# A change to a kernel

A Trainium2 kernel in raw Bass. Each change is traced through the code before it is run; then its result is given, and at the end why.

## The inputs

From the reference program:

~~~python
D_MODEL = 1024
BATCH = 1
SEQ = 256
DEPTH = 1
EPS = 1e-6
GDN_HEADS = 4
GDN_DK = 128
GDN_DV = 128
CONV_K = 4
CHUNK = 64
SWA_HEADS = 8
SWA_DH = 64
DILATED_BRANCHES = ((128, 1), (512, 4), (2048, 16))
SWA_BLOCK = 128
REL_BUCKETS = 32
REL_MAX_DIST = 2048
N_EXPERTS = 32
TOP_K = 4
D_FF = D_MODEL
SWIGLU_LIMIT = 7.0
SWIGLU_ALPHA = 1.702
MOE_BLOCK = 256
IN_WIDTHS = (GDN_HEADS * GDN_DK, GDN_HEADS * GDN_DK, GDN_HEADS * GDN_DV, GDN_HEADS * GDN_DV,
             GDN_HEADS, GDN_HEADS, SWA_HEADS * SWA_DH, SWA_HEADS * SWA_DH, SWA_HEADS * SWA_DH)
IN_DIM = sum(IN_WIDTHS)
CONV_DIM = 2 * GDN_HEADS * GDN_DK + GDN_HEADS * GDN_DV
MIX_WIDTH = GDN_HEADS * GDN_DV + SWA_HEADS * SWA_DH
kernel_name = 'hymba_gdn_dilated_swa_moe'
_drawn_inputs = setup_inputs
def setup_inputs(seed: int = 0) -> dict:
    key = jax.random.key(seed)
    ks = jax.random.split(key, 18)
    f32 = jnp.float32
    L = DEPTH
    nrm = jax.random.normal
    dt = jnp.exp(jax.random.uniform(ks[5], (L, GDN_HEADS), f32, math.log(1e-3), math.log(1e-1)))
    return {
        'x': nrm(ks[0], (BATCH, SEQ, D_MODEL), f32),
        'norm1_w': 1.0 + 0.05 * nrm(ks[1], (L, D_MODEL), f32),
        'w_in': nrm(ks[2], (L, D_MODEL, IN_DIM), f32) * D_MODEL ** -0.5,
        'conv_w': nrm(ks[3], (L, CONV_K, CONV_DIM), f32) * CONV_K ** -0.5,
        'a_log': jnp.log(jax.random.uniform(ks[4], (L, GDN_HEADS), f32, 1.0, 16.0)),
        'dt_bias': dt + jnp.log(-jnp.expm1(-dt)),
        'gdn_norm_w': 1.0 + 0.05 * nrm(ks[6], (L, GDN_DV), f32),
        'q_norm_w': 1.0 + 0.05 * nrm(ks[7], (L, SWA_DH), f32),
        'k_norm_w': 1.0 + 0.05 * nrm(ks[8], (L, SWA_DH), f32),
        'rel_bias': 0.5 * nrm(ks[9], (REL_BUCKETS, SWA_HEADS), f32),
        'w_out': nrm(ks[10], (L, MIX_WIDTH, D_MODEL), f32) * MIX_WIDTH ** -0.5,
        'norm2_w': 1.0 + 0.05 * nrm(ks[11], (L, D_MODEL), f32),
        'w_router': nrm(ks[12], (L, D_MODEL, N_EXPERTS), f32) * D_MODEL ** -0.5,
        'b_router': 0.01 * nrm(ks[13], (L, N_EXPERTS), f32),
        'w_gate_up': nrm(ks[14], (L, N_EXPERTS, D_MODEL, 2 * D_FF), f32) * D_MODEL ** -0.5,
        'b_gate_up': 0.01 * nrm(ks[15], (L, N_EXPERTS, 2 * D_FF), f32),
        'w_down': nrm(ks[16], (L, N_EXPERTS, D_FF, D_MODEL), f32) * D_FF ** -0.5,
        'b_down': 0.01 * nrm(ks[17], (L, N_EXPERTS, D_MODEL), f32),
    }
def setup_inputs(seed=0):
    import zlib
    import numpy as np
    out = dict(_drawn_inputs(seed))
    spreads = {}
    factors = {'k_norm_w': 4.171, 'b_gate_up': 8.0, 'b_down': 8.0}
    for name, (base, spread) in spreads.items():
        noise = np.random.default_rng([zlib.crc32(name.encode()), seed]).standard_normal(out[name].shape)
        drawn = base * np.exp(spread * noise) if base else spread * noise
        out[name] = __import__('jax').numpy.asarray(drawn.astype(out[name].dtype))
    for name, factor in factors.items():
        out[name] = (out[name] * factor).astype(out[name].dtype)
    return out
~~~

## The kernel

This version passes the check below. Parts that the changes do not touch are left out, as marked.

~~~python
import math
from contextlib import ExitStack
import concourse.bass as bass
import numpy as np
from concourse import mybir
ALU = mybir.AluOpType
ACT = mybir.ActivationFunctionType
AX_X = mybir.AxisListType.X
F32 = mybir.dt.float32
I32 = mybir.dt.int32
U32 = mybir.dt.uint32
P = 128
EPS = 1e-6
HG, DK = 4, 128
HS, DH = 8, 64
CONV_K = 4
BRANCHES = ((128, 1), (512, 4), (2048, 16))
REL_BUCKETS, REL_MAX_DIST = 32, 2048
N_EXP, TOP_K = 32, 4
LIMIT, ALPHA = 7.0, 1.702
FINE_BLOCKS = 10
LATE_BLOCKS, LAST_ORDER = 20, 24
SLOTS = 64
MASKED = -1e30
FAR = 1e30
ABSENT = 1024.0
LOWEST = 3e38
def distance_table(seq):
# ... lines 29 to 34 left out
    held = sum(((dist % dil == 0) & (dist <= window)).astype(np.int32) for window, dil in BRANCHES)
    held = np.where(dist < 0, 0, held)
# ... lines 37 to 65 left out
GDN_SEQ = [(t, s) for kind, t, s in ORDER if kind == "gdn"]
# ... lines 67 to 70 left out
class Tally:
    def __init__(self, eng, sem):
        self.eng, self.sem, self.n = eng, sem, 0
    def mark(self, ins):
        ins.then_inc(self.sem, 1)
        self.n += 1
    def step(self, ins):
        self.mark(ins)
        self.eng.wait_ge(self.sem, self.n)
def hybrid_layer(nc, x, norm1_w, w_in, conv_w, a_log, dt_bias, gdn_norm_w, q_norm_w, k_norm_w,
                 rel_bias, w_out, norm2_w, w_router, b_router, w_gate_up, b_gate_up, w_down,
                 b_down, dist_table, out):
    S, D = x.shape[1], x.shape[2]
    T = S // P
    KT = D // P
# ... lines 86 to 92 left out
    with ExitStack() as ctx:
        def sb(name, shape, dt=F32):
            return ctx.enter_context(nc.sbuf_tensor(name, shape, dt))
        def sem(name):
            return ctx.enter_context(nc.semaphore(name))
        SLOT = 2048
        ZPAD, ZSWA, MATS = 12 * (S + 4), 3 * T * 512, 6 * 512
        store = sb("store", [P, 4 * SLOT + ZPAD + ZSWA + MATS + 12 * SLOT])
        REST = 4 * SLOT + ZPAD + ZSWA + MATS
        END = REST + 8 * SLOT
# ... lines 103 to 111 stand in the diff
        zpad = store[:, 4 * SLOT:4 * SLOT + ZPAD].rearrange("p (c s) -> p c s", c=12)
        conv = flow[:, 2 * T * D + 2 * SLOT:].rearrange("p (c s) -> p c s", c=12)
# ... lines 114 to 118 left out
        ident = sb("ident", [P, P])
        ones = sb("ones", [P, P])
        ucum = sb("ucum", [P, P])
        ustr = sb("ustr", [P, P])
        m_in, m_out, m_tri = (gate[:, 1, P * i:P * (i + 1)] for i in range(3))
        iota_p = sb("iota_p", [P, P])
# ... lines 125 to 135 left out
        w2p = sb("w2p", [P, KT])
        nrm = sb("nrm", [P, 8, 32])
        rel = sb("rel", [REL_BUCKETS + 1, HS])
# ... lines 139 to 145 stand in the diff
        junk = bias[:].rearrange("p h s -> p (h s)").rearrange("p (t d) -> p t d", t=T)
# ... lines 147 to 153 stand in the diff
                    G=a1m[:, 2 * t], H=a1m[:, 2 * t + 1], I=zswa[:, t], V=zswa[:, 2 + t])
# ... lines 155 to 161 left out
        pad, xgT, gt, up, sg, actT = (cv[:, m] for m in range(6))
        qk = qkT[:].rearrange("p a b s -> p (a b s)").rearrange("p (m n) -> p m n", n=512)
        actT_last, SGT_last = pad, xgT[:, 0:S]
        yb = qk[:, 0]
        wr = yb[:, 0:KT * N_EXP].rearrange("p (k e) -> p k e", e=N_EXP)
        bdn = store[:, REST - 1024:REST - 512]
# ... lines 168 to 174 stand in the diff
        GB = qk[:, 2, 256 + T * MAXB:256 + 2 * T * MAXB].rearrange("p (t b) -> p t b", t=T)
# ... lines 176 to 182 left out
        mask = [r3[:, 384 + 32 * t:416 + 32 * t] for t in range(T)]
        rm = [RM[:, t, 0:N_EXP] for t in range(T)]
# ... lines 185 to 190 left out
        more, end, beg, cnt, extra_at = (col[0:N_EXP, c:c + 1] for c in (24, 25, 26, 27, 28))
        minus_one = col[0:N_EXP, 3:4]
        within, beyond = (tables[:, 192 + P * i:192 + P * (i + 1)] for i in range(2))
        win_of, jump = r3[:, 448:480], r3[:, 480:512]
        at = [left[t][:, 0:N_EXP] for t in range(T)]
        pos4 = nrm[:, 7, 8:16]
        bank = [ctx.enter_context(nc.psum_tensor(f"bank{i}", [P, 512], F32)) for i in range(8)]
        swa_s = [bank[5], bank[6]]
        fd_dram = nc.dram_tensor("bias_by_distance", [HS, P, TW], F32, kind="Internal").ap()
        ld_x = [sem(f"ld_x{t}") for t in range(T)]
        ld_nrows, ld_w2p, ld_ba, ld_small, ld_rel = (
            sem(n) for n in ("ld_nrows", "ld_w2p", "ld_ba", "ld_small", "ld_rel"))
        ld_win = [sem(f"ld_win{i}") for i in range(4)]
        ld_wout, ld_wr, ld_moe = sem("ld_wout"), sem("ld_wr"), sem("ld_moe")
        ld_tile = [sem(f"ld_tile{i}") for i in range(6)]
        ld_extra = sem("ld_extra")
        ld_end = [sem(f"ld_end{i}") for i in range(3)]
        st_dist, ld_bias, st_out = sem("st_dist"), sem("ld_bias"), sem("st_out")
        consts, rel_one = sem("consts"), sem("rel_one")
        dve_step, act_step, pool_step = sem("dve_step"), sem("act_step"), sem("pool_step")
        w12_psum, w12_ready, wr_ready = sem("w12_psum"), sem("w12_ready"), sem("wr_ready")
        x_sq, diag_ready, xT_psum, xnT_ready = sem("x_sq"), sem("diag_ready"), sem("xT_psum"), sem("xnT_ready")
        dist_psum, dist_ready, cw_ready = (sem(n) for n in ("dist_psum", "dist_ready", "cw_ready"))
        z_psum, z_evac, ba_psum = sem("z_psum"), sem("z_evac"), sem("ba_psum")
        ba_fold = sem("ba_fold")
        dec_dve, dec_act, g_ready, ug_ready = sem("dec_dve"), sem("dec_act"), sem("g_ready"), sem("ug_ready")
        gc_psum, gcrow_psum, gap_ready, e_ready = (
            sem(n) for n in ("gc_psum", "gcrow_psum", "gap_ready", "e_ready"))
        swa_sq, swa_ss, swa_root, swa_normed = sem("swa_sq"), sem("swa_ss"), sem("swa_root"), sem("swa_normed")
        qkT_psum = sem("qkT_psum")
        conv_ready, silu_ready, gsilu = sem("conv_ready"), sem("silu_ready"), sem("gsilu")
        l2_sq, l2_psum, l2_root, l2_done = sem("l2_sq"), sem("l2_psum"), sem("l2_root"), sem("l2_done")
# ... lines 223 to 230 stand in the diff
            sem(n) for n in ("cnt_psum", "nb_ready", "end_psum", "rank_psum", "rt_psum", "rt_ready", "tab_psum",
                             "tab_ready"))
        w_used = sem("w_used")
        wgu_used, wdn_used = sem("wgu_used"), sem("wdn_used")
        g_min, sig_ready, act_ready, actT_psum, actT_ready = (
            sem(n) for n in ("g_min", "sig_ready", "act_ready", "actT_psum", "actT_ready"))
        nbl_psum, rmT_ready, gT_made = sem("nbl_psum"), sem("rmT_ready"), sem("gT_made")
        S_ready, SG_ready, oh_ready, SGT_psum, SGT_ready = (
# ... lines 239 to 247 stand in the diff
        PIECES = [512, 0, 1024, C_SWA, C_SWA + 512, C_SWA + 1024, C_GATE]
        CONV_AT = {1: 4, 2: 6, 3: 0, 4: 2, 5: 8, 6: 10}
# ... lines 250 to 258 left out
        def piece(j):
            at = slot_at(2 * (j % 4))
            return store[:, at:at + 2 * SLOT].rearrange("p (k n) -> p k n", n=512)
        def heads(ap, h=HG):
            return ap.rearrange("p (h n) -> p h n", h=h)
        def wide(cols, n):
            return cols.unsqueeze(2).to_broadcast([cols.shape[0], cols.shape[1], n])
# ... lines 266 to 273 stand in the diff
                src = w_gate_up[0][e_ap, half * 4 * P:(half + 1) * 4 * P, :]
                return src.rearrange("a (p m i) n -> p m (a i n)", p=P, m=2)[:, m]
            half = tile - 4
            src = w_down[0][e_ap, half * 4 * P:(half + 1) * 4 * P, :]
# ... lines 278 to 280 left out
        def expert_half(e_ap, half):
            src = w_gate_up[0][e_ap, half * 4 * P:(half + 1) * 4 * P, :]
# ... lines 283 to 286 left out
        def _(sp):
            sp.dma_start(hx[:, 0, :], x[0, 0:P, :]).then_inc(ld_x[0], 16)
            sp.dma_start(hx[:, 1, :], x[0, P:2 * P, :]).then_inc(ld_x[1], 16)
            sp.dma_start(dtab, dist_table).then_inc(ld_rel, 16)
            sp.dma_start(cw_rows, conv_w[0].rearrange("i (c p) -> (i c) p", p=P)).then_inc(ld_rel, 16)
            for j, c0 in enumerate(PIECES):
# ... lines 293 to 295 left out
                if j == 3:
                    sp.wait_ge(dist_ready, 1)
                    sp.dma_start(fd_dram, fdist.unsqueeze(1).to_broadcast([HS, P, TW])).then_inc(st_dist, 16)
# ... lines 299 to 328 left out
            sp.wait_ge(h_psum, 2 * T)
# ... lines 330 to 387 left out
            dst, src = [tile_dst(i, odd) for i in range(2)], [expert_tile(bass.ds(e_last, 1), 4 + i) for i in range(2)]
# ... lines 389 to 447 left out
        def _(act):
# ... lines 449 to 456 left out
            xs = Tally(act, x_sq)
            for t in range(T):
                act.wait_ge(ld_x[t], 16)
                st.step(act.activation(junk[:, t, :], hx[:, t, :], ACT.Square, accum_out=nrm[:, 0, t:t + 1]))
                xs.mark(act.activation(nrm[:, 1, t:t + 1], nrm[:, 0, t:t + 1], ACT.Sqrt, bias=col[:, 0:1],
                                       scale=1.0 / D))
# ... lines 463 to 475 left out
            def evac(u):
                act.wait_ge(z_psum, {1: 1, 0: 2}.get(u, u + 1))
                src = bank[z_bank(u)]
# ... lines 479 to 488 left out
            def flip(u):
# ... lines 490 to 492 left out
                z.mark(act.activation(qkT[:, a, :, t * P:(t + 1) * P],
                                      heads(bank[z_bank(f"f{u}")][:]), ACT.Copy,
                                      scale=col[:, 17 + a:18 + a]))
# ... lines 496 to 540 left out
            for u in range(4):
                act.wait_ge(l2_psum, u + 1)
                q = u >= 2
                st.mark(act.activation(a1m[:, u], bank[L2_BANK[u]][:], ACT.Ln, bias=col[:, 1:2] if q else col[:, 0:1],
                                       scale=float(DK) if q else 1.0))
            act.wait_ge(act_step, st.n)
            for u in range(4):
                lr.mark(act.activation(a1m[:, u], a1m[:, u], ACT.Exp, scale=-0.5))
            evac(6)
# ... lines 550 to 560 stand in the diff
                if t:
                    act.wait_ge(lg_psum, t)
                hl.mark(act.copy(hnT[:, 0:4], heads(bank[2 * t][:])))
            def h_sums(t):
                square_half(t, 0)
                st.step(act.activation(nrm[:, 0, 4 + t:5 + t], nrm[:, 0, 2 * t:2 * t + 1], ACT.Identity,
                                       bias=col[:, 0:1], scale=1.0 / D))
                h_left(t)
# ... lines 569 to 574 stand in the diff
            def fetch_table(func):
                st.step(act.activation(nrm[:, 0, 8:9], col[:, 2:3], func))
            for kind, a, s in ORDER:
# ... lines 578 to 588 left out
                elif kind == "gdn":
# ... lines 590 to 597 left out
                    elif s in ACT_STAGES:
                        act.wait_ge(gdn_psum, PE_DONE[a, s])
                        dst = {3: "E", 4: "N", 5: "E", 7: "N", 8: "E", 9: "N"}[s]
# ... lines 601 to 610 left out
                elif kind == "T":
                    act.wait_ge(pt_psum, a + 1)
                    if a >= 2:
                        act.wait_ge(o_psum, a - 1)
# ... lines 615 to 624 stand in the diff
                act.wait_ge(g_min, b + 1)
                act.activation(sg, gt, ACT.Sigmoid, scale=ALPHA).then_inc(sig_ready, 1)
            def evacuate(b):
                act.wait_ge(SGT_psum, b + 1)
                act.copy(SGT, bank[7][:, 0:S]).then_inc(SGT_ready, 1)
# ... lines 630 to 635 left out
            def output(b, src):
                act.wait_ge(wdn_used, 2 * b + 2)
                act.copy(yb, src[:]).then_inc(y_ready, 1)
            def expert_block(b):
                gated(b)
                evacuate(b)
                window(b + 1)
                output(b, bank[7])
            act.wait_ge(pad_ready, 1)
            act.wait_ge(win_ready, 1)
            with act.Fori(0, FINE_BLOCKS // 2) as pair:
                for i in range(2):
                    gated(2 * pair + i)
                    evacuate(2 * pair + i)
                    act.wait_ge(xs_ready, 2 * pair + (2 * i + 2))
# ... lines 651 to 658 left out
            act.wait_ge(xs_ready, 16)
# ... lines 660 to 667 left out
            act.copy(SGT_last, bank[6][:, 0:S]).then_inc(SGT_ready, 1)
            output(two_less, bank[7])
            output(two_less + 1, bank[5])
            for t in range(T):
                act.wait_ge(acc_done, 2 * t + 2)
                act.copy(hx[:, t, 512:D], bank[2 * t + 1][:]).then_inc(out_right, 1)
                act.wait_ge(out_right, t + 1)
                act.dma_start(out[0, t * P:(t + 1) * P, 512:D], hx[:, t, 512:D]).then_inc(st_right, 16)
        @block.vector
        def _(dve):
# ... lines 678 to 714 left out
            cr, l2 = Tally(dve, conv_ready), Tally(dve, l2_done)
            def convolve(u):
                dve.wait_ge(z_evac, evacuated(u))
                pair = (CONV_AT[u], CONV_AT[u] + 1)
# ... lines 719 to 776 left out
            sr = Tally(dve, S_ready)
            def h_add(t):
                for hf in range(2):
                    dve.wait_ge(h_psum, 2 * t + hf + 1)
                    v = hx[:, t, hf * 512:(hf + 1) * 512]
                    hr.mark(dve.tensor_tensor(v, bank[H_BANK[2 * t + hf]][:], v, ALU.add))
            def h_right(t):
                dve.wait_ge(hT_psum, 2 * t + 2)
                hrt.mark(dve.tensor_copy(hnT[:, 4:8], heads(bank[2 * t + 1][:])))
            def router(t):
                dve.wait_ge(h_sq, t + 1)
# ... lines 788 to 795 left out
                mr.mark(dve.tensor_scalar(mask[t], left[t][:, 0:N_EXP], 1e38, None, ALU.is_gt))
                st.mark(dve.tensor_scalar(gone[t], left[t][:, 0:N_EXP], 1e38, -ABSENT, ALU.is_gt, ALU.mult))
# ... lines 798 to 807 stand in the diff
                st.step(dve.reduce_sum(nrm[:, 7, 2 + t:3 + t], share[t], AX_X))
                st.step(dve.reciprocal(nrm[:, 7, 4 + t:5 + t], nrm[:, 7, 2 + t:3 + t]))
                st.mark(dve.tensor_scalar(gates[t], share[t], nrm[:, 7, 4 + t:5 + t], None, ALU.mult))
            n_exp = 0
            for kind, a, s in ORDER:
# ... lines 813 to 849 left out
                if kind == "gdn":
# ... lines 851 to 861 left out
                        st.step(dve.tensor_copy(m["D"], X[:]))
# ... lines 863 to 867 left out
                        st.step(dve.tensor_copy(m["D"], Y[:]))
# ... lines 869 to 874 left out
                        gdn.mark(dve.tensor_copy(m["D"], Y[:]))
                    elif s == "K":
                        st.step(dve.tensor_tensor(heads(m["I"]), heads(Y[:]), wide(gd[:, 10, t], P), ALU.mult))
# ... lines 878 to 885 left out
                            st.mark(dve.tensor_tensor(heads(m["I"]), heads(Y[:]), wide(gd[:, 8, t], P), ALU.mult))
# ... lines 887 to 892 left out
                            gdn.mark(dve.tensor_copy(m["D"], X[:]))
                        else:
                            st.step(dve.tensor_tensor(heads(m["F"]), heads(Y[:]), wide(gd[:, 7, t], P), ALU.mult))
                            gdn.mark(dve.tensor_tensor(m["D"], X[:], m["F"], ALU.add))
# ... lines 897 to 899 left out
                    elif s == "N":
                        dve.wait_ge(gdn_act, ACT_DONE[t, "N"])
                        dve.wait_ge(gsilu, 1)
                        st.step(dve.reciprocal(nrm[:, 6, 4 * t:4 * t + 4], nrm[:, 6, 4 * t:4 * t + 4]))
                        st.step(dve.tensor_tensor(heads(m["D"]), heads(m["D"]), wide(nrm[:, 6, 4 * t:4 * t + 4], P),
                                                  ALU.mult))
                        gdn.mark(dve.tensor_tensor(m["D"], m["D"], gate[:, t], ALU.mult))
# ... lines 907 to 944 left out
            dve.tensor_copy(oh_cur, oh4[:, 0:1].to_broadcast([P, SLOTS])).then_inc(oh_ready, 1)
# ... lines 946 to 955 left out
            dve.wait_ge(xgT_psum, 1)
# ... lines 957 to 972 stand in the diff
                st.step(f(1))
            both(lambda t: dve.scalar_tensor_tensor(out=at[t], in0=rm[t], scalar=float(SLOTS), in1=jump,
                                                    op0=ALU.is_ge, op1=ALU.mult))
            both(lambda t: dve.tensor_tensor(at[t], at[t], rm[t], ALU.add))
            both(lambda t: dve.scalar_tensor_tensor(out=at[t], in0=at[t], scalar=-1.0, in1=win_of, op0=ALU.mult,
                                                    op1=ALU.subtract))
# ... lines 979 to 1002 stand in the diff
                                            RM[:, t, bass.ds(b, 1)], GB[:, t, bass.ds(b, 1)],
                                            ALU.is_equal, ALU.mult)
                ins.then_inc(SG_ready, 1)
                dve.wait_ge(wgu_used, 4 * b + 4)
                dve.tensor_scalar(gt, bank[4][:], LIMIT, None, ALU.min).then_inc(g_min, 1)
                dve.tensor_scalar(up, bank[5][:], LIMIT, -LIMIT, ALU.min, ALU.max).then_inc(up_step, 1)
                dve.wait_ge(up_step, 2 * b + 1)
                dve.wait_ge(g_min, b + 1)
                dve.scalar_tensor_tensor(out=up, in0=up, scalar=1.0, in1=gt, op0=ALU.add,
                                         op1=ALU.mult).then_inc(up_step, 1)
                if not last:
                    dve.tensor_copy(oh_cur, oh4[:, bass.ds(b + 1, 1)].to_broadcast([P, SLOTS])
                                    ).then_inc(oh_ready, 1)
                dve.wait_ge(up_step, 2 * b + 2)
# ... lines 1017 to 1032 stand in the diff
                                        gates[t].unsqueeze(1).to_broadcast([P, 4, N_EXP])))
            nb = Tally(dve, nb_ready)
            st.step(dve.tensor_scalar(more, cnt, float(SLOTS), None, ALU.is_gt))
            for j in range(2, S // SLOTS):
# ... lines 1037 to 1044 stand in the diff
            st.step(dve.tensor_scalar(oh, iota_b[:], beg, None, ALU.is_ge))
            st.step(dve.scalar_tensor_tensor(out=oh, in0=iota_b[:], scalar=end, in1=oh, op0=ALU.is_lt,
# ... lines 1047 to 1064 left out
                "p (t b) -> p t b", t=T)[:, :, more_b]))
# ... lines 1066 to 1074 stand in the diff
            expert_block(two_less + 1, last=True)
            for t in range(T):
                dve.wait_ge(acc_done, 2 * t + 1)
                dve.tensor_copy(hx[:, t, 0:512], bank[2 * t][:]).then_inc(out_left, 1)
        @block.tensor
        def _(pe):
# ... lines 1081 to 1114 left out
            def unit(u, ks=range(KT), cs=(0, 1)):
                if ks[0] or cs[0]:
                    dst = bank[z_bank(u)]
                elif u in LATE_UNITS:
                    take_shared(("z", u, None))
                    dst = bank[z_bank(u)]
                else:
                    dst = ring_bank(u)
# ... lines 1123 to 1129 left out
                j, half = divmod(u - 1, 2)
# ... lines 1131 to 1190 left out
            def project(i, ks):
                t, hf = divmod(i, 2)
                for k in ks:
                    lhsT = mix_gdn[:, k] if k < HG else mix_swa[:, k - HG]
# ... lines 1195 to 1211 stand in the diff
                pe.wait_ge(h_ready, i + 1)
# ... lines 1213 to 1216 left out
            def logits(t, half):
# ... lines 1218 to 1221 left out
                pe.wait_ge(hT_right if half else hT_left, t + 1)
                for k in range(4 * half, 4 * half + 4):
                    ins = mm(bank[4][:, 32 * t:32 * t + N_EXP], hnT[:, k], wr[:, k, :],
                             start=k == 0, stop=k == KT - 1)
                if half:
# ... lines 1227 to 1236 stand in the diff
                    c = (k % 4) * P + (k // 4) * SLOTS
                    ins = mm(bank[6][:, c:c + SLOTS], h_rows(t, k), SEL[:, t, :], start=(t, k) == (0, 0),
                             stop=t == T - 1, skip_group_check=True)
                return ins
            for kind, a, s in ORDER:
# ... lines 1242 to 1262 left out
                if kind == "f":
                    pe.wait_ge(swa_normed, a + 1)
                    dst = ring_bank(f"f{a}")
# ... lines 1266 to 1287 left out
                if kind == "gdn":
                    t, m = a, MAT[a]
                    X, Y, Z = bank[2 * t], bank[2 * t + 1], bank[4]
                    at = GDN_SEQ.index((t, s))
                    before = [q for q in GDN_SEQ[:at] if q[0] == t]
                    if before:
                        pe.wait_ge(gdn_dve, DVE_DONE[before[-1]])
# ... lines 1295 to 1359 left out
                if kind == "S":
# ... lines 1361 to 1363 left out
                    for i in range(2 if g >= 2 else 4):
                        r = i % 2
                        pair, qt0, n = (g - 2, 1, S) if g >= 2 else (2 * g + i // 2, 0, P)
# ... lines 1367 to 1395 left out
            turn(2)
# ... lines 1397 to 1447 stand in the diff
            def late_tables():
# ... lines 1449 to 1455 left out
                pe.wait_ge(nb_ready, 1)
# ... lines 1457 to 1465 stand in the diff
                mm(bank[4][0:1, 192:192 + MAXB], extra_at, oh, start=True, stop=False)
# ... lines 1467 to 1475 left out
                       start=True, stop=True)
# ... lines 1477 to 1484 stand in the diff
                    pe.wait_ge(ld_moe, 16 * 6)
# ... lines 1486 to 1515 left out
            def turns(b, chunk=None):
                turn_gates(b)
# ... lines 1518 to 1523 stand in the diff
                last = last_at is not None
                dst, turned = (bank[5], actT_last) if last else (bank[7], actT)
                at = last_at if last else slot_at(8)
                early = isinstance(b, int)
                if early and (b, half) == (1, 0):
                    pe.wait_ge(ld_extra, 16)
                elif not last:
                    pe.wait_ge(ld_tile[4 + half], 16 * b if half == 0 and not early else 16 * (b + 1))
                for f in range(4 * half, 4 * half + 4):
                    if last and f in (0, 4, 6):
                        pe.wait_ge(ld_end[max(0, f // 2 - 1)], 16)
                    w = store[:, at + f * D:at + (f + 1) * D]
                    if early and (b, half) == (1, 0):
                        w = extra[:, f * D:(f + 1) * D]
                    c = (f % 4) * P + (f // 4) * SLOTS
                    for hf in range(2):
                        ins = mm(dst[SLOTS * hf:SLOTS * (hf + 1), :], turned[:, c:c + SLOTS],
                                 w[:, hf * 512:(hf + 1) * 512], start=f == 0, stop=f == KT - 1)
                ins.then_inc(wdn_used, 1)
# ... lines 1543 to 1555 stand in the diff
                pe.wait_ge(y_ready, b)
                combine()
                rest(b)
            def last_two(b, odd):
                gate_up(b, odd, tiled=FINE_BLOCKS + 2)
                pe.wait_ge(y_ready, b)
# ... lines 1562 to 1570 left out
                pe.wait_ge(y_ready, b + 1)
                combine()
                down(b + 1, 1, last_at=slot_at(0, odd))
                pe.wait_ge(SGT_ready, b + 2)
# ... lines 1575 to 1585 stand in the diff
            four_less = pe.value_load(nbl[0:1, MAXB + 3:MAXB + 4], min_val=N_EXP - 4, max_val=NB_MAX - 4)
# ... lines 1587 to 1615 left out
~~~

## The check

Each version is built for the chip and then run in the instruction-level simulator with its race detector on. The run must end, and the outputs must be finite and agree with the reference within bounds. A version can fail by a data race, a semaphore race, a deadlock, NaN or inf, wrong values, a read of memory that it has not written, or a refusal by the build. The simulator fills memory that was never written with NaN and refuses most reads of bytes that still belong to an earlier tile.

## Change 1, to the kernel above

~~~diff
--- before.py
+++ after.py
@@ -103,9 +103,10 @@
         SIDE = END + 2 * SLOT
         assert ZPAD + ZSWA + MATS >= 4 * SLOT + 1024
         flow = sb("flow", [P, T * D + 2 * SLOT + T * D + 12 * S])
-        arena1 = flow[:, 0:T * D].rearrange("p (t d) -> p t d", t=T)
+        hx = flow[:, 0:T * D].rearrange("p (t d) -> p t d", t=T)
         extra = flow[:, T * D:T * D + 2 * SLOT]
-        hx = flow[:, T * D + 2 * SLOT:2 * T * D + 2 * SLOT].rearrange("p (t d) -> p t d", t=T)
+        arena = flow[:, T * D + 2 * SLOT:2 * T * D + 2 * SLOT]
+        arena1 = arena.rearrange("p (t d) -> p t d", t=T)
         arena2 = store[:, END:END + KT * S].rearrange("p (k s) -> p k s", k=KT)
         zswa = store[:, 4 * SLOT + ZPAD:4 * SLOT + ZPAD + ZSWA].rearrange("p (u n) -> p u n", n=512)
         qkT = sb("qkT", [P, 2, HS // 2, S])
@@ -139,7 +140,7 @@
         parity = sb("parity", [1, MAXB], I32)
         nbl = sb("nbl", [1, 64], I32)
         win_at = sb("win_at", [1, MAXB], I32)
-        squares = arena1
+        hn = arena1
         xnT = arena2
         hnT = conv[:, 0:HG].rearrange("p c s -> p (c s)").rearrange("p (k n) -> p k n", n=P)
         diag = [sc[:, t, 0:P] for t in range(T)]
@@ -147,7 +148,7 @@
         baT, fold = gate[:, 0, 0:S], nrm[:, 7, 16:16 + 2 * HG]
         mix_gdn, mix_swa = conv[:, HG:2 * HG], conv[:, 2 * HG:3 * HG]
         ug = arena1[:, 0, :].rearrange("p (t n) -> p t n", t=T)
-        a1m = flow[:, 0:T * D].rearrange("p (m n) -> p m n", n=512)
+        a1m = arena.rearrange("p (m n) -> p m n", n=512)
         zpm = store[:, 4 * SLOT:4 * SLOT + 6 * 512].rearrange("p (m n) -> p m n", n=512)
         MAT = [dict(N=mats[:, 3 * t + 0], L=mats[:, 3 * t + 1], A=mats[:, 3 * t + 2],
                     D=zpm[:, 3 * t + 0], E=zpm[:, 3 * t + 1], F=zpm[:, 3 * t + 2],
@@ -168,7 +169,6 @@
         SGT = qk[:, 1, 0:S]
         SEL = qk[:, 1, S:S + T * SLOTS].rearrange("p (t s) -> p t s", t=T)
         chosen = [qk[:, 1, S:S + P], rows_sel[:]]
-        chosen_end = [sg[:, S * t:S * (t + 1)] for t in range(T)]
         oh_cur = qk[:, 1, S + T * SLOTS:S + T * SLOTS + SLOTS]
         SG = qk[:, 2, 0:T * 2 * SLOTS].rearrange("p (t s) -> p t s", t=T)
         RM = qk[:, 2, 256:256 + T * MAXB].rearrange("p (t b) -> p t b", t=T)
@@ -223,8 +223,8 @@
         gdn_psum, gdn_dve, gdn_act = sem("gdn_psum"), sem("gdn_dve"), sem("gdn_act")
         s_psum, s_max, p_exp, p_ready, pt_psum, pt_ready, o_psum, o_ready = (
             sem(n) for n in ("s_psum", "s_max", "p_exp", "p_ready", "pt_psum", "pt_ready", "o_psum", "o_ready"))
-        h_psum, h_ready, h_sq, h_rstd, hT_psum, hT_left, hT_right = (
-            sem(n) for n in ("h_psum", "h_ready", "h_sq", "h_rstd", "hT_psum", "hT_left", "hT_right"))
+        h_psum, h_ready, h_sq, h_rstd, hn_ready, hT_psum, hT_left, hT_right = (
+            sem(n) for n in ("h_psum", "h_ready", "h_sq", "h_rstd", "hn_ready", "hT_psum", "hT_left", "hT_right"))
         lg_psum, lg_max, lg_exp, mask_ready, gates_ready, gT_psum, gT_ready = (
             sem(n) for n in ("lg_psum", "lg_max", "lg_exp", "mask_ready", "gates_ready", "gT_psum", "gT_ready"))
         cnt_psum, nb_ready, end_psum, rank_psum, rt_psum, rt_ready, tab_psum, tab_ready = (
@@ -239,9 +239,9 @@
             sem(n) for n in ("S_ready", "SG_ready", "oh_ready", "SGT_psum", "SGT_ready"))
         xgT_psum, xgT_ready, y_ready, acc_done, out_ready = (
             sem(n) for n in ("xgT_psum", "xgT_ready", "y_ready", "acc_done", "out_ready"))
-        counts_ready, off_psum, win_ready, pad_ready, chosen_ready, ch_psum, xs_ready = (
+        counts_ready, off_psum, win_ready, pad_ready, chosen_ready, ch_psum, held, xs_ready = (
             sem(n) for n in ("counts_ready", "off_psum", "win_ready", "pad_ready", "chosen_ready", "ch_psum",
-                             "xs_ready"))
+                             "held", "xs_ready"))
         up_step, out_left, out_right, st_right = (sem(n) for n in ("up_step", "out_left", "out_right", "st_right"))
         block = ctx.enter_context(nc.Block())
         win = w_in[0].rearrange("(k p) n -> p k n", p=P)
@@ -266,8 +266,7 @@
         def each_head(mask):
             return mask.unsqueeze(1).to_broadcast([P, HG, P])
         def h_rows(t, k):
-            half, i = divmod(k, 4)
-            return hx[:, t, 512 * half:512 * (half + 1)].rearrange("q (p i) -> q i p", i=4)[:, i]
+            return hn[:, t, k * P:(k + 1) * P]
         def expert_tile(e_ap, tile):
             if tile < 4:
                 half, m = divmod(tile, 2)
@@ -550,11 +549,11 @@
             silu(5)
             silu(6)
             gdn, pe_, pr = Tally(act, gdn_act), Tally(act, p_exp), Tally(act, pt_ready)
-            gs, hs, hl, le = (Tally(act, q) for q in (gsilu, h_sq, hT_left, lg_exp))
+            gs, hs, hl, hnr, le = (Tally(act, q) for q in (gsilu, h_sq, hT_left, hn_ready, lg_exp))
             def square_half(t, hf):
                 act.wait_ge(h_ready, 2 * t + hf + 1)
                 c = slice(hf * 512, (hf + 1) * 512)
-                st.step(act.activation(squares[:, t, c], hx[:, t, c], ACT.Square,
+                st.step(act.activation(hn[:, t, c], hx[:, t, c], ACT.Square,
                                        accum_out=nrm[:, 0, 2 * t + hf:2 * t + hf + 1]))
             def h_left(t):
                 act.wait_ge(hT_psum, 2 * t + 1)
@@ -569,6 +568,11 @@
                 square_half(t, 1)
                 hs.mark(act.activation(nrm[:, 1, t:t + 1], nrm[:, 0, 2 * t + 1:2 * t + 2], ACT.Sqrt,
                                        bias=nrm[:, 0, 4 + t:5 + t], scale=1.0 / D))
+            def h_normed(t):
+                act.wait_ge(h_rstd, t + 1)
+                hnr.mark(act.activation(hn[:, t, :].rearrange("q (h i p) -> q h i p", h=2, i=4),
+                                        hx[:, t, :].rearrange("q (h p i) -> q h i p", h=2, i=4), ACT.Copy,
+                                        scale=nrm[:, 1, 2 + t:3 + t]))
             def exps(t):
                 act.wait_ge(lg_max, t + 1)
                 le.mark(act.activation(ex[t], lg[t][:, 0:N_EXP], ACT.Exp, bias=nrm[:, 7, t:t + 1]))
@@ -615,10 +619,12 @@
                     pr.mark(act.copy(pt[:, a % 2], bank[7][:]))
                 elif kind == "R":
                     h_sums(a)
+                    h_normed(a)
                 elif kind == "G":
                     exps(a)
                     fetch_table(ACT.Sqrt)
             h_sums(1)
+            h_normed(1)
             exps(1)
             fetch_table(ACT.Sigmoid)
             def gated(b):
@@ -798,10 +804,9 @@
                 lm.step(dve.tensor_scalar(nrm[:, 7, t:t + 1], top[t][:, 0:1], -1.0, None, ALU.mult))
             def place(t):
                 dve.wait_ge(rank_psum, t + 1)
-                st.step(dve.scalar_tensor_tensor(out=rm[t], in0=bank[1][:, 32 * t:32 * t + N_EXP], scalar=ABSENT,
+                st.step(dve.scalar_tensor_tensor(out=rm[t], in0=bank[7][:, 32 * t:32 * t + N_EXP], scalar=ABSENT,
                                                  in1=gone[t], op0=ALU.add, op1=ALU.add))
-                sr.mark(dve.tensor_scalar(SEL[:, t, :], iota_p[:, 0:SLOTS], rm[t][:, 0:1], nrm[:, 1, 2 + t:3 + t],
-                                          ALU.is_equal, ALU.mult))
+                sr.mark(dve.tensor_scalar(SEL[:, t, :], iota_p[:, 0:SLOTS], rm[t][:, 0:1], None, ALU.is_equal))
             def shares(t):
                 dve.wait_ge(lg_exp, t + 1)
                 st.step(dve.tensor_tensor(share[t], ex[t], mask[t], ALU.mult))
@@ -957,16 +962,16 @@
             turned_rows().then_inc(xgT_ready, 1)
             shares(1)
             dve.wait_ge(cnt_psum, 1)
-            st.step(dve.tensor_copy(cnt, bank[1][0:N_EXP, 64:65]))
+            st.step(dve.tensor_copy(cnt, bank[7][0:N_EXP, 64:65]))
             st.step(dve.tensor_scalar(within, ones[0:N_EXP, :], cnt, float(SLOTS), ALU.mult, ALU.min))
             Tally(dve, counts_ready).mark(dve.scalar_tensor_tensor(out=beyond, in0=ones[0:N_EXP, :], scalar=cnt,
                                                                    in1=within, op0=ALU.mult, op1=ALU.subtract))
             dve.wait_ge(off_psum, 1)
-            Tally(dve, win_ready).mark(dve.tensor_scalar(win_at[0:1, 0:N_EXP], bank[1][0:1, 96:96 + N_EXP], float(KT),
+            Tally(dve, win_ready).mark(dve.tensor_scalar(win_at[0:1, 0:N_EXP], bank[7][0:1, 96:96 + N_EXP], float(KT),
                                                          None, ALU.mult))
-            st.mark(dve.tensor_scalar(extra_at, bank[1][0:N_EXP, 65:66], -float(SLOTS), None, ALU.add))
-            st.step(dve.tensor_copy(win_of, bank[1][:, 96:96 + N_EXP]))
-            st.step(dve.scalar_tensor_tensor(out=jump, in0=bank[1][:, 128:128 + N_EXP], scalar=-float(SLOTS),
+            st.mark(dve.tensor_scalar(extra_at, bank[7][0:N_EXP, 65:66], -float(SLOTS), None, ALU.add))
+            st.step(dve.tensor_copy(win_of, bank[7][:, 96:96 + N_EXP]))
+            st.step(dve.scalar_tensor_tensor(out=jump, in0=bank[7][:, 128:128 + N_EXP], scalar=-float(SLOTS),
                                              in1=win_of, op0=ALU.add, op1=ALU.subtract))
             def both(f):
                 st.mark(f(0))
@@ -979,24 +984,37 @@
             both(lambda t: dve.max(top[t], at[t]))
             both(lambda t: dve.tensor_scalar(pos4[:, 4 * t:4 * t + 4], top[t][:, 0:4], -1.0, None, ALU.mult))
             cr = Tally(dve, chosen_ready)
-            def choose(chunk, dst):
+            def choose(chunk):
                 if chunk:
                     st.step(dve.tensor_scalar(pos4, pos4, -float(P), None, ALU.add))
-                both(lambda t: dve.tensor_scalar(dst[t], iota_p[:], pos4[:, 4 * t:4 * t + 1], None, ALU.is_equal))
+                both(lambda t: dve.tensor_scalar(chosen[t], iota_p[:], pos4[:, 4 * t:4 * t + 1], None, ALU.is_equal))
                 for k in range(1, TOP_K):
-                    both(lambda t: dve.scalar_tensor_tensor(out=dst[t], in0=iota_p[:],
-                                                            scalar=pos4[:, 4 * t + k:4 * t + k + 1], in1=dst[t],
-                                                            op0=ALU.is_equal, op1=ALU.add))
-                for t in range(T):
-                    cr.mark(dve.tensor_scalar(dst[t], dst[t], nrm[:, 1, 2 + t:3 + t], None, ALU.mult))
+                    for t in range(T):
+                        ins = dve.scalar_tensor_tensor(out=chosen[t], in0=iota_p[:],
+                                                       scalar=pos4[:, 4 * t + k:4 * t + k + 1], in1=chosen[t],
+                                                       op0=ALU.is_equal, op1=ALU.add)
+                        if k == TOP_K - 1:
+                            cr.mark(ins)
+                        elif t:
+                            st.step(ins)
+                        else:
+                            st.mark(ins)
             xs = Tally(dve, xs_ready)
-            def sorted_rows(at, n, k0, ks, src):
-                xs.mark(dve.tensor_tensor(
-                    flow[:, KT * at:KT * (at + n)].rearrange("p (s k) -> p k s", k=KT)[:, k0:k0 + ks],
-                    src[:].rearrange("p (k s) -> p k s", k=ks), wide(w2p[:, k0:k0 + ks], n), ALU.mult))
+            hold, hd = (up, sg), Tally(dve, held)
+            def sorted_half(chunk, half):
+                at = KT * P * chunk
+                return flow[:, at:at + KT * P].rearrange("p (s k) -> p k s", k=KT)[:, 4 * half:4 * half + 4]
+            def sorted_rows(chunk):
+                for half in range(2):
+                    dve.wait_ge(ch_psum, 2 * chunk + half + 1)
+                    src, w2 = heads(bank[6 - half][:]), wide(w2p[:, 4 * half:4 * half + 4], P)
+                    if chunk == 6:
+                        hd.mark(dve.tensor_tensor(heads(hold[half]), src, w2, ALU.mult))
+                    else:
+                        xs.mark(dve.tensor_tensor(sorted_half(chunk, half), src, w2, ALU.mult))
             def expert_block(b, last=False, chunk=None):
                 if chunk is not None:
-                    choose(chunk, chosen)
+                    choose(chunk)
                 for t in range(T):
                     ins = dve.tensor_scalar(SG[:, t, :].rearrange("p (a s) -> p a s", a=2),
                                             iota_p[:, 0:SLOTS].unsqueeze(1).to_broadcast([P, 2, SLOTS]),
@@ -1017,16 +1035,17 @@
                 dve.wait_ge(sig_ready, b + 1)
                 dve.tensor_tensor(gt.rearrange("q (c r) -> q r c", c=4), up.rearrange("q (r c) -> q r c", c=4),
                                   sg.rearrange("q (r c) -> q r c", c=4), ALU.mult).then_inc(act_ready, 1)
-                if chunk is not None:
-                    dve.wait_ge(ch_psum, 2 * chunk + 1)
-                    sorted_rows(P * chunk, P, 0, 4, bank[6])
                 dve.wait_ge(actT_psum, b + 1)
                 dve.tensor_copy(actT_last if last else actT, bank[4][:]).then_inc(actT_ready, 1)
                 if chunk is not None:
-                    dve.wait_ge(ch_psum, 2 * chunk + 2)
-                    sorted_rows(P * chunk, P, 4, 4, bank[6])
+                    sorted_rows(chunk)
             for b in range(FINE_BLOCKS):
-                expert_block(b, chunk={0: 0, 1: 1, 2: 2, 4: 3, 6: 4, 8: 5}.get(b))
+                expert_block(b, chunk={0: 0, 1: 1, 2: 2, 4: 3, 6: 4, 8: 5, 9: 6}.get(b))
+            choose(7)
+            sorted_rows(7)
+            dve.wait_ge(held, 2)
+            for half in range(2):
+                xs.mark(dve.tensor_copy(sorted_half(6, half), heads(hold[half])))
             g4 = Tally(dve, gates_ready)
             for t in range(T):
                 g4.mark(dve.tensor_copy(gates4[t].rearrange("p (c e) -> p c e", c=4),
@@ -1037,8 +1056,6 @@
                 ins = dve.scalar_tensor_tensor(out=more, in0=cnt, scalar=float(j * SLOTS), in1=more,
                                                op0=ALU.is_gt, op1=ALU.add)
                 (st.step if j < S // SLOTS - 1 else nb.mark)(ins)
-            for c in range(2):
-                choose(6 + c, [chosen_end[t][:, P * c:P * (c + 1)] for t in range(T)])
             dve.wait_ge(end_psum, 1)
             tr = Tally(dve, tab_ready)
             st.step(dve.tensor_scalar(col[0:N_EXP, 25:27], bank[4][0:N_EXP, 1:3], float(N_EXP), None, ALU.add))
@@ -1066,9 +1083,6 @@
             tr.mark(dve.tensor_copy(oh4[:, more_b], bank[5][:, 256 + N_EXP:256 + MAXB]))
             tr.step(dve.tensor_copy(GB[:, :, more_b], bank[5][:, 128:128 + T * MAXB].rearrange(
                 "p (t b) -> p t b", t=T)[:, :, more_b]))
-            dve.wait_ge(ch_psum, 14)
-            for k0, src in ((4, bank[4]), (6, bank[5]), (0, bank[6]), (2, bank[7])):
-                sorted_rows(6 * P, 2 * P, k0, 2, src)
             two_less = dve.value_load(nbl[0:1, MAXB + 1:MAXB + 2], min_val=N_EXP - 2, max_val=NB_MAX - 2)
             with dve.Fori(FINE_BLOCKS, two_less + 1) as b:
                 expert_block(b)
@@ -1195,17 +1209,15 @@
                     last = mm(bank[H_BANK[i]][:], lhsT[:, t * P:(t + 1) * P],
                               wout[:, k, hf * 512:(hf + 1) * 512], start=k == HG, stop=k == HG - 1)
                 return last
+            def add_residual(t, hf):
+                mm(bank[2 * t + hf][:], ident[:], hx[:, t, 512 * hf:512 * (hf + 1)], start=True, stop=False,
+                   skip_group_check=True)
             def add_mixture(t):
                 pe.wait_ge(gT_ready, t + 1)
                 for hf in range(2):
                     rows = slice(2 * N_EXP + N_EXP * hf, 3 * N_EXP + N_EXP * hf)
                     mm(bank[2 * t + hf][:], gT[t][rows, :], bdn[rows, :], start=False, stop=False,
                        skip_group_check=True)
-                for hf in range(2):
-                    mm(bank[2 * t + hf][:], ident[:], hx[:, t, 512 * hf:512 * (hf + 1)], start=False, stop=False,
-                       skip_group_check=True)
-            def keep_clock():
-                mm(bank[0][:, 0:S], ones[:], ones[:].unsqueeze(1).to_broadcast([P, 2, P]), start=True, stop=True)
             ht, lp, rk = (Tally(pe, q) for q in (hT_psum, lg_psum, rank_psum))
             def turn(i):
                 t, q = divmod(i, 2)
@@ -1227,10 +1239,10 @@
                     lp.mark(ins)
             def ranks(t):
                 pe.wait_ge(mask_ready, t + 1)
-                ins = mm(bank[1][:, 32 * t:32 * t + N_EXP], ustr[:], mask[t], start=t == 0, stop=True,
+                ins = mm(bank[7][:, 32 * t:32 * t + N_EXP], ustr[:], mask[t], start=t == 0, stop=True,
                          skip_group_check=True)
                 if t == 0:
-                    ins = mm(bank[1][:, 32:64], ones[:], mask[0], start=False, stop=False, skip_group_check=True)
+                    ins = mm(bank[7][:, 32:64], ones[:], mask[0], start=False, stop=False, skip_group_check=True)
                 rk.mark(ins)
             def gather(t):
                 for k in range(KT):
@@ -1397,51 +1409,48 @@
             hp.mark(project(3, range(2, HG)))
             logits(1, 0)
             turn(3)
-            keep_clock()
+            add_residual(0, 0)
             logits(1, 1)
             pe.wait_ge(S_ready, 1)
+            pe.wait_ge(hn_ready, 1)
             gather(0)
-            keep_clock()
             ranks(1)
-            keep_clock()
+            add_residual(0, 1)
+            pe.wait_ge(hn_ready, T)
             pe.wait_ge(S_ready, T)
             gather(1).then_inc(xgT_psum, 1)
             for t in range(T):
-                ins = mm(bank[1][0:N_EXP, 64:65], mask[t], ones[:, 0:1], start=t == 0, stop=t == T - 1,
+                ins = mm(bank[7][0:N_EXP, 64:65], mask[t], ones[:, 0:1], start=t == 0, stop=t == T - 1,
                          skip_group_check=True)
             Tally(pe, cnt_psum).mark(ins)
             def offsets():
                 before = ustr[0:N_EXP, 0:N_EXP]
                 pe.wait_ge(counts_ready, 1)
-                mm(bank[1][:, 96:96 + N_EXP], within, before, start=True, stop=True, skip_group_check=True)
-                mm(bank[1][:, 128:128 + N_EXP], within, ones[0:N_EXP, 0:N_EXP], start=False, stop=False,
+                mm(bank[7][:, 96:96 + N_EXP], within, before, start=True, stop=True, skip_group_check=True)
+                mm(bank[7][:, 128:128 + N_EXP], within, ones[0:N_EXP, 0:N_EXP], start=False, stop=False,
                    skip_group_check=True)
-                mm(bank[1][:, 128:128 + N_EXP], beyond, before, start=False, stop=True, skip_group_check=True)
-                mm(bank[1][0:N_EXP, 65:66], before, beyond[:, 0:1], start=False, stop=False, skip_group_check=True)
-                Tally(pe, off_psum).mark(mm(bank[1][0:N_EXP, 65:66], ones[0:N_EXP, 0:N_EXP], within[:, 0:1],
+                mm(bank[7][:, 128:128 + N_EXP], beyond, before, start=False, stop=True, skip_group_check=True)
+                mm(bank[7][0:N_EXP, 65:66], before, beyond[:, 0:1], start=False, stop=False, skip_group_check=True)
+                Tally(pe, off_psum).mark(mm(bank[7][0:N_EXP, 65:66], ones[0:N_EXP, 0:N_EXP], within[:, 0:1],
                                             start=False, stop=True, skip_group_check=True))
             def chunk_half(c, half):
                 if half == 0:
                     pe.wait_ge(chosen_ready, T * c + T)
-                if not (isinstance(c, int) and (c, half) == (0, 0)):
-                    pe.wait_ge(xs_ready, 2 * c + half)
+                if isinstance(c, int) and c == 7:
+                    pe.wait_ge(held, half + 1)
+                elif not isinstance(c, int) or c:
+                    pe.wait_ge(xs_ready, 2 * c + (half - 1))
                 for i in range(4):
                     for t in range(T):
-                        ins = mm(bank[6][:, i * P:(i + 1) * P], h_rows(t, 4 * half + i), chosen[t], start=t == 0,
-                                 stop=t == T - 1)
+                        ins = mm(bank[6 - half][:, i * P:(i + 1) * P], h_rows(t, 4 * half + i), chosen[t],
+                                 start=t == 0, stop=t == T - 1)
                 ins.then_inc(ch_psum, 1)
-            def chunk_end(ks):
-                for k in ks:
-                    dst = bank[(6, 7, 4, 5)[k // 2]][:, (k % 2) * S:(k % 2 + 1) * S]
-                    for t in range(T):
-                        ins = mm(dst, h_rows(t, k), chosen_end[t], start=t == 0, stop=t == T - 1)
-                ins.then_inc(ch_psum, 1)
-            def combine(first=False, final=False):
+            def combine(final=False):
                 turned = SGT_last if final else SGT
                 for t in range(T):
                     for hf in range(2):
                         last = mm(bank[2 * t + hf][:], turned[SLOTS * hf:SLOTS * (hf + 1), t * P:(t + 1) * P],
-                                  yb[SLOTS * hf:SLOTS * (hf + 1), :], start=first, stop=False,
+                                  yb[SLOTS * hf:SLOTS * (hf + 1), :], start=False, stop=False,
                                   skip_group_check=True)
                         if final:
                             last.then_inc(acc_done, 1)
@@ -1457,9 +1466,6 @@
                 mm(bank[4][0:N_EXP, 1:2], ucum[0:N_EXP, 0:N_EXP], more, start=True, stop=True)
                 mm(bank[4][0:N_EXP, 2:3], ustr[0:N_EXP, 0:N_EXP], more, start=True, stop=True)
                 Tally(pe, end_psum).mark(mm(bank[4][0:1, 4:5], ones[0:N_EXP, 0:1], more, start=True, stop=True))
-                pe.wait_ge(chosen_ready, 8 * T)
-                pe.wait_ge(y_ready, FINE_BLOCKS)
-                chunk_end(range(4))
                 pe.wait_ge(rt_ready, 1)
                 pe.wait_ge(tab_ready, 5)
                 mm(bank[4][0:1, 128:128 + MAXB], col[0:N_EXP, 8:9], oh, start=True, stop=True)
@@ -1477,8 +1483,6 @@
                 ins = mm(bank[5][:, 256:256 + MAXB], rep4[:], oh, start=True, stop=True)
                 Tally(pe, tab_psum).mark(ins)
                 pe.wait_ge(tab_ready, 10)
-                chunk_end(range(4, KT))
-                pe.wait_ge(xs_ready, 16)
             def gate_up(b, odd, whole=False, tiled=None):
                 first = isinstance(b, int) and b == 0
                 if first:
@@ -1518,6 +1522,8 @@
                 if chunk is not None:
                     chunk_half(chunk, 0)
                 turn_act(b)
+                if chunk is not None:
+                    chunk_half(chunk, 1)
                 pe.wait_ge(actT_ready, b + 1)
                 pe.wait_ge(SGT_ready, b + 1)
             def down(b, half, last_at=None):
@@ -1543,13 +1549,14 @@
             def rest(b, chunk=None):
                 turns(b, chunk)
                 down(b, 0)
-                if chunk is not None:
-                    chunk_half(chunk, 1)
+                if isinstance(chunk, int) and chunk == 6:
+                    chunk_half(7, 0)
+                    chunk_half(7, 1)
                 down(b, 1)
             def expert_block(b, odd, chunk=None):
                 gate_up(b, odd)
                 pe.wait_ge(y_ready, b)
-                combine(first=isinstance(b, int))
+                combine()
                 rest(b, chunk)
             def later_block(b, odd, tiled=None):
                 gate_up(b, odd, whole=tiled is None, tiled=tiled)
@@ -1575,11 +1582,15 @@
                 pe.wait_ge(y_ready, b + 2)
                 combine(final=True)
             gate_up(0, 0)
+            add_residual(1, 0)
+            add_residual(1, 1)
             rest(0, 0)
             expert_block(1, 1, 1)
-            with pe.Fori(1, FINE_BLOCKS // 2) as pair:
+            with pe.Fori(1, FINE_BLOCKS // 2 - 1) as pair:
                 expert_block(2 * pair, 0, pair + 1)
                 expert_block(2 * pair + 1, 1)
+            expert_block(FINE_BLOCKS - 2, 0, 5)
+            expert_block(FINE_BLOCKS - 1, 1, 6)
             late_tables()
             two_less = pe.value_load(nbl[0:1, MAXB + 1:MAXB + 2], min_val=N_EXP - 2, max_val=NB_MAX - 2)
             three_less = pe.value_load(nbl[0:1, MAXB + 2:MAXB + 3], min_val=N_EXP - 3, max_val=NB_MAX - 3)
~~~

### Trace

1. Hunks in order.
- `flow`: `hx` moves to columns 0:2048. `extra` stays at 2048:6144. `arena`/`arena1`/`a1m` move to 6144:8192.
- `squares` becomes `hn` (arena1). `chosen_end` goes.
- New semaphores `hn_ready` and `held`.
- `h_rows` reads `hn[:, t, k*P:(k+1)*P]`.
- ACT: squares go into `hn`, and `h_normed` writes scaled, permuted rows.
- DVE: ranks, counts and offsets are read from bank 7. SEL and `chosen` lose the rstd factor.
- DVE: `sorted_rows(chunk)` reads banks 6 and 5. Chunk 6 is held in `up`/`sg`, and chunk 7 follows the loop.
- PE: `add_residual` opens banks 0..3, ranks use bank 7, `chunk_half` writes bank `6 - half`, and `chunk_end` and `keep_clock` go. The loop covers pairs 1..3, with blocks 8 and 9 unrolled.

2. Permutation and scale. `h_normed` writes `(h i p)` from `(h p i)`, so block k = 4h+i holds elements 512h+4p+i. The old `h_rows` gave the same elements. The rstd factor sits in `hn` once and is gone from SEL and `chosen`. The access has three free dims and stays in SBUF, which ACT may read and write. The squares in `hn` precede `hs`, and `h_normed` waits `h_rstd`, t+1. PE waits `hn_ready` 1 before `gather(0)` and T before `gather(1)`. Values agree.

3. Residual. `add_residual(0, 0)` writes bank 0 where `keep_clock` did. Bank 1 is written after `logits(1, 1)`, by which time the t=0 transposes have been consumed through `hT_right`. Each covers all 512 columns with `start=True`, and `combine` and `add_mixture` use `start=False`. Could sorted chunk 0 destroy `hx` first? Chunks 0 and 1 overwrite columns 0:2048, but DVE needs `ch_psum` 1. PE issues that after `add_residual(1, 0)` and `(1, 1)`, and matmuls complete in program order. The residual reads are closed.

4. Bank 7 for ranks. `ranks(0)` is called in left-out lines, so its place beside the SWA transposes, which also use bank 7, is not visible. Flags match the old bank 1 use. DVE reads the offsets before `choose(0)` and the first SG. No finding from the printed lines.

5. Counts. DVE chunks fall at blocks 0, 1, 2, 4, 6, 8, 9. PE has 0 and 1 directly, pairs 1, 2, 3 give chunks 2, 3, 4 at blocks 2, 4, 6, then 5 at block 8 and 6 at block 9. `chosen_ready` gains T per choose, so chunk c waits 2c+2. `xs_ready` is 2 after chunk 0 and 12 after chunk 5. Chunk 6 gives only `held` 2, chunk 7 brings `xs_ready` to 14, and the two copies reach 16. PE half waits for chunk 2 are 3 and 4, and for chunk 6 are 11 and 12. Chunk 7 waits `held` 1 and 2. ACT's block 9 asks for 12, and its later wait is 16. Nothing deadlocks here.

6. Bank 5 reuse. In block 2, chunk 2 half 1 is written to bank 5 after `turn_act`. DVE reads it after the actT copy and raises `xs_ready` to 6. Next, `gate_up(3)` writes bank 5. What orders it? `actT_ready` 3 precedes that read. ACT's wait in block 2 is `2 * 1 + 2` = 4, which covers only chunk 1. SG of block 3 comes after the read on DVE, but whether `gate_up` waits on it is in left-out lines. This is a possible race and stays open.

7. Held chunk. `up` takes half 0 and `sg` half 1 in block 9. `turn_act` reads `gt`, not `up`. ACT's next sigmoid waits `g_min` 11, which DVE raises after its copies out of `hold`. Both buffers are safe.

8. Memory under the sorted rows. Chunk c occupies `flow` columns 1024c to 1024c+1023. Chunks 0 and 1 cover `hx`, 2 to 5 cover `extra`, and chunk 6 covers 6144:7168, which is `hn[:, 0]`. Chunk 7 covers 7168:8192, which is `hn[:, 1]`. The source of every `chunk_half` is `hn`, so chunk 6 is held back. `extra` is read in block 1's `down(1, 0)`, and the first write over it is chunk 2 in block 2. That part is ordered by `ch_psum`.

9. Is chunk 7 held back as well? On PE, block 9's `rest` runs `chunk_half(7, 0)` then `chunk_half(7, 1)`. Half 0 needs `chosen_ready` 16 and `held` 1, and ends with `ch_psum` 15. Half 1 needs `held` 2, already met by `sorted_rows(6)`. It then issues eight matmuls reading `h_rows(t, 4..7)`. For t=1 these are `hn[:, 1, 512:1024]`, flow columns 7680:8192.
On DVE, `sorted_rows(7)` with half 0 runs `dve.wait_ge(ch_psum, 2 * chunk + half + 1)`, which is 15. Only `chunk == 6` takes the hold branch, so it executes `xs.mark(dve.tensor_tensor(sorted_half(chunk, half), src, w2, ALU.mult))`. `sorted_half(7, 0)` starts at 7168 and is viewed `(s k)` with k in 0..3, so it writes 7168 + 8s + {0,1,2,3} for s = 0..127. For s = 64 that is 7680..7683, the first columns of `h_rows(1, 4)`. From s = 64 to 127, half of the columns of `h_rows(1, 4..7)` are overwritten.

10. Does anything order that write after PE's half 1 reads? The DVE wait is 15, and half 1 raises 16 only at its end. PE's half 1 waits on nothing DVE issues after `held` 2, so the reads are not ordered after the write either. PE and DVE are independent engines that synchronise only through semaphores. Both start on `ch_psum` 15 being reached, so they overlap in time too. If the write lands first, wrong rows would also reach chunk 7.

11. The copies of chunk 6 into `hn[:, 0]` come after `sorted_rows(7)` half 1, which waited `ch_psum` 16, so those are ordered. Bank 5 after chunk 7 is reused in `late_tables` behind `gates_ready`, which DVE marks later. Both close.

12. Weighing. The conflict in step 9 is unordered on every schedule and visible in printed lines: a DVE write of `flow` 7168:8192 against PE reads of `hn[:, 1]`. The bank 5 matter of step 6 would come earlier but hangs on unseen lines, and it is of the same class. Wrong values would be the secondary effect. The forecast is that the race detector reports a data race.

Verdict before the run: it fails with a data race (chance of passing: 4 in 100).

### Result

The version failed with a data race.

~~~text
PsumBankConflict: PSUM bank conflict (core 0): PE WRITE(bank5) and the earlier DVE READ(bank5) both use PSUM bank 5, partitions 0-31, and nothing orders them: the earlier instruction is DVE instruction #286 and engine PE is only synchronized with DVE instructions through #284.
Prior Instruction I-2044 : DVE TensorTensor wait:S[ch_psum]>=2 out=[dt.float32@flow_set+4:[[11264, 128], [1, 4], [8, 128]]] in=[dt.float32@bank5_set:[[512, 128], [1, 512]], dt.float32@w2p_set+4:[[8, 128], [1, 4], [0, 128]]] op=AluOpType.mult  update:S[xs_ready]++1
Current Instruction I-3309 :  PE Matmult out=[dt.float32@bank5_set:[[512, 64], [1, 512]]] in=[dt.float32@store_set+2706992:[[42032, 32], [1, 512]], dt.float32@qkT_set+131968:[[2048, 32], [1, 64]]] start_tensor_calc=True stop_tensor_calc=False tile_size=(32, 64) tile_position=(64, 0) 
~~~

## Trying a fix

Step 6 named this missing order. It strikes first at chunk 0: DVE #286 reads bank 5 for half 1, PE knows DVE only through #284, and I-3309, likely in `gate_up(1)`, writes that bank. `rest` must end by waiting for `xs_ready` 2 * chunk + 2.

~~~diff
--- before.py
+++ after.py
@@ -1007,5 +1007,5 @@
             def sorted_rows(chunk):
                 for half in range(2):
-                    dve.wait_ge(ch_psum, 2 * chunk + half + 1)
+                    dve.wait_ge(ch_psum, 2 * chunk + (2 if chunk == 7 else half + 1))
                     src, w2 = heads(bank[6 - half][:]), wide(w2p[:, 4 * half:4 * half + 4], P)
                     if chunk == 6:
@@ -1554,4 +1554,6 @@
                     chunk_half(7, 1)
                 down(b, 1)
+                if chunk is not None:
+                    pe.wait_ge(xs_ready, 2 * chunk + 2)
             def expert_block(b, odd, chunk=None):
                 gate_up(b, odd)
@@ -1590,6 +1592,7 @@
                 expert_block(2 * pair, 0, pair + 1)
                 expert_block(2 * pair + 1, 1)
-            expert_block(FINE_BLOCKS - 2, 0, 5)
-            expert_block(FINE_BLOCKS - 1, 1, 6)
+            with pe.Fori(FINE_BLOCKS // 2 - 1, FINE_BLOCKS // 2) as pair:
+                expert_block(2 * pair, 0, 5)
+                expert_block(2 * pair + 1, 1, 6)
             late_tables()
             two_less = pe.value_load(nbl[0:1, MAXB + 1:MAXB + 2], min_val=N_EXP - 2, max_val=NB_MAX - 2)
~~~

The wait frees bank 5 before each next block; after chunk 6 its count, 14, means chunk 7 was read. Waiting for `ch_psum` 16 closes step 9. Integer blocks 8 and 9 make `down` treat them as `early`: block 8 asks `ld_tile[4]` for 144, likely one load too many and a deadlock, so a one-trip loop keeps `b` symbolic. DVE needs nothing that PE issues after the waits. Left-out lines remain the risk; passing is likelier than not. Chance of passing: 70 in 100.

The patched version deadlocked.

~~~text
DeadlockException: Deadlock detected!
simulate(): machine quiescent with 45 timeline(s) still parked — deadlock:
  core 0 I-1374: parked on SemWait { wait: SyncWait { sync_type: semaphore, id: 202, ant_name: Some("wdn_used"), wait_mode: sem_ge_reg, wait_value: None, wait_reg: Some("Activation_tmp_1371") }, receive_overhead_ns: 8 }
  core 0 I-1376: parked on DeviceAcquire { device: Engine { engine: Activation, component: WAIT_STAGE }, role: OTHER, parts: DeviceParts { mask: 65535, mode: 0 } }
  core 0 I-1378: parked on DeviceAcquire { device: Engine { engine: Activation, component: WAIT_STAGE }, role: OTHER, parts: DeviceParts { mask: 65535, mode: 0 } }
  core 0 I-1380: parked on DeviceAcquire { device: Engine { engine: Activation, component: WAIT_STAGE }, role: OTHER, parts: DeviceParts { mask: 65535, mode: 0 } }
[cut]
~~~

### A second try, on top of the first

The bank 5 conflict is gone; a deadlock that it hid now shows, so the first patch fell short. The cut message has ACT I-1374 waiting on `wdn_used`, a count in a register, likely `output` of an even block: PE never finished that block's `down`. Two printed waits can hold PE. If a one-trip loop yields a plain integer, block 8 is still `early` in `down` and asks `ld_tile[4]` for 16 * 9 = 144; block 1 read `extra`, so likely only 128 have come. `chunk_half` also adds -1 to a register count, which may not be lowered as meant. `early` must name blocks 0 and 1 alone, and since `rest` now waits for 2 * chunk + 2, `chunk_half` can ask plainly for 2 * c.

~~~diff
--- before.py
+++ after.py
@@ -1440,5 +1440,5 @@
                     pe.wait_ge(held, half + 1)
                 elif not isinstance(c, int) or c:
-                    pe.wait_ge(xs_ready, 2 * c + (half - 1))
+                    pe.wait_ge(xs_ready, 2 * c)
                 for i in range(4):
                     for t in range(T):
@@ -1531,5 +1531,5 @@
                 dst, turned = (bank[5], actT_last) if last else (bank[7], actT)
                 at = last_at if last else slot_at(8)
-                early = isinstance(b, int)
+                early = isinstance(b, int) and b < 2
                 if early and (b, half) == (1, 0):
                     pe.wait_ge(ld_extra, 16)
~~~

With `early` limited to blocks 0 and 1, block 8 asks `ld_tile[4]` for 128 and block 9 for 144, whether `b` is an integer or a register value. The count 2 * c was already reached at the end of the `rest` that carried chunk c - 1, so it cannot block and frees banks 6 and 5 alike. The parked PE wait is not printed, so the diagnosis may miss; later blocks are also untested. Chance of passing: 60 in 100.

The patched version passed the check.

The patched version passed in the simulator and was not run on a chip. It cures the bank 5 order. The runs fit `early` as the cause of the hang, but no run tested that line, the one-trip loop, `2 * c` or the `ch_psum` 16 wait alone. "so a one-trip loop keeps `b` symbolic" was a guess, and it was wrong if `early` was the cause. The second try changed the line with -1 too. Half 0 of chunk 7 now waits for half 1.

## Why change 1 failed

The rule for the first fault comes from the message and the PSUM page of the Trainium skill: accesses by two engines to one bank and quadrant must be ordered. Before the change chunks 0 to 5 used bank 6, whose next chunk write waited on `xs_ready`; the change put half 1 in bank 5, where `gate_up` leaves its up result for DVE. A chip could be harmed, depending on timing: overlap raises `PSUM_COLLISION` with wrong reads, and an early matmul overwrites the unread gather.

The rule for the second, likely the cause of the deadlock: a load count tied to the type of an index must still hold when the loop is unrolled. `isinstance(b, int)` meant blocks 0 and 1 while blocks 8 and 9 ran with a loop value.

The trace in hindsight. The class was reached mainly through step 9, a different race from the reported one. Step 6 saw the real mechanism, in block 2 rather than block 0, but left it open because `gate_up` is left out. Step 12 put it second, and the report was of bank 5 at chunk 0, not of `flow` against `hn[:, 1]`.

Step 5's "Nothing deadlocks here" does not hold either: it counted `chosen_ready`, `xs_ready` and `held`, but not `ld_tile[4]`, whose wait depends on `early`. The ninth load refills the same `slot_at(8)` and presumably waits for block 8's `down` (the load loop is left out). The deadlock of the first try fits this, with ACT waiting on `wdn_used`, though the wait that held PE is not printed.

Step 9 recounts correctly: `sorted_half(7, 0)` reaches 7680 at s = 64, the start of `h_rows(1, 4)`. That race was not run as a failure; the patched version removes it by waiting for `ch_psum` 16 before either half of chunk 7 is read. The first run settles step 6's doubt. Step 4 rests on left-out lines.

To carry over. When a change moves a scratch result into a PSUM bank that a later matmul group reuses, find, from the first block on, the semaphore that the reader raises after its last read and that PE awaits, directly or through another engine, before the next write. A copy that the same reader makes earlier does not cover it. When it also unrolls a loop, recheck each test on the type of the index.
